# A change to a kernel

A Trainium2 kernel in Tile for eight cores. Each change is traced through the code before it is run; then its result is given, and at the end why.

## The inputs

From the reference program:

~~~python
D_MODEL = 1024
BATCH = 1
SEQ = 512
DEPTH = 2
N_MEM = 256
HEAD_DIM = 64
ROPE_DIM = HEAD_DIM // 4
ROPE_THETA = 500000.0
RMS_EPS = 1e-6
N_TOK_HEADS = 12
N_MEM_HEADS = 4
MIX_WIDTH = (N_TOK_HEADS + N_MEM_HEADS) * HEAD_DIM
MEM_Q = N_MEM_HEADS * HEAD_DIM
D_FF = ((8 * D_MODEL // 3 + 255) // 256) * 256
Q_BLOCK = 128
DSA_KV_RANK = 128
DSA_NOPE = HEAD_DIM - ROPE_DIM
IDX_HEADS = 8
IDX_DIM = 64
DSA_TOPK_MAX = 256
DSA_COLS = [N_TOK_HEADS * HEAD_DIM, DSA_KV_RANK, ROPE_DIM,
            IDX_HEADS * IDX_DIM, IDX_DIM, IDX_HEADS, MEM_Q]
NSA_GROUPS = 2
NSA_HPG = N_TOK_HEADS // NSA_GROUPS
CMP_LEN = 32
CMP_STRIDE = 16
CMP_HIDDEN = 128
SLC_LEN = 64
SLC_TOP_MAX = 16
WIN = 512
NSA_Q_BLOCK = 64
FORCE_SCORE = 1e9
NSA_KV = NSA_GROUPS * HEAD_DIM
NSA_COLS = [N_TOK_HEADS * HEAD_DIM, NSA_KV, NSA_KV, NSA_KV, NSA_KV, NSA_KV, NSA_KV,
            N_TOK_HEADS * 3, MEM_Q]
N_A = (DEPTH + 1) // 2
N_B = DEPTH // 2
kernel_name = "hybrid_dsa_nsa_memory_trunk"
def setup_float32(seed: int = 0) -> dict:
    key = jax.random.key(0)
    ks = jax.random.split(key, 24)
    def w(k, shape, fan_in):
        return jax.random.normal(k, shape, jnp.float32) * fan_in ** -0.5
    def gain(k, shape):
        return 1.0 + 0.02 * jax.random.normal(k, shape, jnp.float32)
    return {
        "x": jax.random.normal(ks[0], (BATCH, SEQ, D_MODEL), jnp.float32),
        "mem": jax.random.normal(ks[1], (BATCH, N_MEM, D_MODEL), jnp.float32),
        "attn_norm": gain(ks[2], (DEPTH, D_MODEL)),
        "mem_norm": gain(ks[3], (DEPTH, D_MODEL)),
        "ffn_norm": gain(ks[4], (DEPTH, D_MODEL)),
        "final_norm": gain(ks[5], (D_MODEL,)),
        "dsa_w_in": w(ks[6], (N_A, D_MODEL, sum(DSA_COLS)), D_MODEL),
        "dsa_ckv_norm": gain(ks[7], (N_A, DSA_KV_RANK)),
        "dsa_w_uk": w(ks[8], (N_A, DSA_KV_RANK, DSA_NOPE), DSA_KV_RANK),
        "dsa_w_uv": w(ks[9], (N_A, DSA_KV_RANK, HEAD_DIM), DSA_KV_RANK),
        "nsa_w_in": w(ks[10], (N_B, D_MODEL, sum(NSA_COLS)), D_MODEL),
        "nsa_cmp_pos_k": 0.1 * jax.random.normal(ks[11], (N_B, CMP_LEN, HEAD_DIM), jnp.float32),
        "nsa_cmp_pos_v": 0.1 * jax.random.normal(ks[12], (N_B, CMP_LEN, HEAD_DIM), jnp.float32),
        "nsa_cmp_k_w1": w(ks[13], (N_B, CMP_LEN * HEAD_DIM, CMP_HIDDEN), CMP_LEN * HEAD_DIM),
        "nsa_cmp_k_w2": w(ks[14], (N_B, CMP_HIDDEN, HEAD_DIM), CMP_HIDDEN),
        "nsa_cmp_v_w1": w(ks[15], (N_B, CMP_LEN * HEAD_DIM, CMP_HIDDEN), CMP_LEN * HEAD_DIM),
        "nsa_cmp_v_w2": w(ks[16], (N_B, CMP_HIDDEN, HEAD_DIM), CMP_HIDDEN),
        "mem_w_kv": w(ks[17], (DEPTH, D_MODEL, 2 * MEM_Q), D_MODEL),
        "w_o": w(ks[18], (DEPTH, MIX_WIDTH, D_MODEL), MIX_WIDTH),
        "ffn_w_in": w(ks[19], (DEPTH, D_MODEL, 2 * D_FF), D_MODEL),
        "ffn_w_down": w(ks[20], (DEPTH, D_FF, D_MODEL), D_FF),
    }
def setup_float32(seed=0):
    import zlib
    import numpy as np
    out = dict(_drawn_inputs(seed))
    spreads = {}
    factors = {'attn_norm': 2.761,
     'mem_norm': 8.0,
     'ffn_norm': 2.759,
     'final_norm': 7.303,
     'dsa_ckv_norm': 8.0,
     'nsa_cmp_pos_k': 8.0,
     'nsa_cmp_pos_v': 8.0}
    for name, (base, spread) in spreads.items():
        noise = np.random.default_rng([zlib.crc32(name.encode()), seed]).standard_normal(out[name].shape)
        drawn = base * np.exp(spread * noise) if base else spread * noise
        out[name] = __import__('jax').numpy.asarray(drawn.astype(out[name].dtype))
    for name, factor in factors.items():
        out[name] = (out[name] * factor).astype(out[name].dtype)
    return out
def setup_inputs():
    return {k: jnp.asarray(v).astype(jnp.bfloat16) for k, v in setup_float32(0).items()}
~~~

## The kernel

This version passes the check below. Parts that the changes do not touch are left out, as marked.

~~~python
import math
import numpy as np
import ml_dtypes
from concourse import mybir
import concourse.bass as bass
from concourse.kernels.custom_comms.mesh import tile_mesh_allgather_device, tile_mesh_alltoall_device
F32 = mybir.dt.float32
BF = mybir.dt.bfloat16
H16 = mybir.dt.float16
ACT = mybir.ActivationFunctionType
ALU = mybir.AluOpType
AX = mybir.AxisListType
# ... lines 13 to 50 left out
def kernel(tc, ins, outs):
    nc = tc.nc
    V, S, P, T, Y = nc.vector, nc.scalar, nc.gpsimd, nc.tensor, nc.sync
# ... lines 54 to 58 left out
    d_jm = nc.inline_tensor((np.arange(96)[:, None] % 6 == np.arange(6)[None, :]).astype(np.float32), name="jm")
    d_rot = nc.inline_tensor(n_rot, name="rot")
    d_idf = nc.inline_tensor(eye, name="idf")
    rows = np.arange(768)
# ... lines 63 to 68 left out
    with tc.sbuf_pool(name="sb", bufs=1) as sb, tc.sbuf_pool(name="rot", bufs=2) as rot, tc.sbuf_pool(name="rot3", bufs=3) as rot3, \
# ... lines 70 to 75 left out
        def px(shape, dt=F32):
            return ps1.tile(shape, dt, name="x", tag="x")
        def pt(shape, dt=F32):
            return ptile("t", shape, dt)
        def pS(shape=(128, 512)):
            return ps4.tile(list(shape), F32, name="S", tag="S")
        def sbt(name, shape, dt=F32, tag=None):
            return sb.tile(shape, dt, name=name, tag=tag or name)
        warm = sbt("warm", [1, 2])
        V.memset(warm[:], 0.0)
        S.activation(out=warm[:], in_=warm[:], func=ACT.Exp)
# ... lines 87 to 93 left out
        S.dma_start(out=idf[:], in_=d_idf[:])
        load_x(Y, 0)
        S.dma_start(out=gall[0:16, :], in_=ins["attn_norm"].rearrange("a (k p) -> (a k) p", p=128))
# ... lines 97 to 102 left out
        S.dma_start(out=tab2[:], in_=d_tab[bass.ds(pid, 1)].rearrange("o u c -> (o u) c"))
# ... lines 104 to 123 left out
        ent = sbt("ent", [128, 384], BF)
# ... lines 125 to 127 left out
        jm = sbt("jm", [96, 6])
        Y.dma_start(out=jm[:], in_=d_jm[:])
        rotm = sbt("rotm", [128, 128], H16)
        Y.dma_start(out=rotm[:], in_=d_rot[:])
        idb = sbt("idb", [128, 128], BF)
        V.tensor_copy(out=idb[:], in_=idf[:])
        idh = sbt("idh", [128, 128], H16)
        V.tensor_copy(out=idh[:], in_=idf[:])
# ... lines 136 to 142 left out
        V.tensor_tensor(out=istk[:], in0=idf[:, 0:64], in1=idf[:, 64:128], op=ALU.add)
# ... lines 144 to 166 left out
        V.tensor_copy(out=gT[:, 0:16], in_=gps[:])
# ... lines 168 to 170 left out
        V.tensor_tensor(out=xgf[:], in0=xps[:], in1=gbc(0, 64), op=ALU.mult)
        xhl = sbt("xhl", [128, 8, 128], BF)
        S.copy(out=xhl[:, :, 0:64], in_=xgf[:])
        V.tensor_tensor(out=xhl[:, :, 64:128], in0=xgf[:], in1=xhl[:, :, 0:64], op=ALU.subtract)
        ss0 = sbt("ss0", [64, 1])
        junk = sbt("junk", [128, 1024], BF)
        S.activation(out=junk[0:64, :], in_=xt[:], func=ACT.Square, accum_out=ss0[:])
        V.tensor_scalar(out=ss0[:], in0=ss0[:], scalar1=1.0 / 1024, scalar2=EPS, op0=ALU.mult, op1=ALU.add)
# ... lines 179 to 181 left out
        V.tensor_scalar(out=rs8[:], in0=rs0[0:64, :], scalar1=0.125, scalar2=None, op0=ALU.mult)
        xT = sbt("xT0", [128, 8, 64], F32, "xr0")
        S.copy(out=xT[:], in_=xps[:])
        x16 = sbt("x16", [128, 8, 64], H16)
        V.tensor_copy(out=x16[:], in_=xgf[:])
# ... lines 187 to 191 left out
        for k in range(8):
            T.matmul(p1[:, 144:216], lhsT=xhl[:, k, :], rhs=w0[:, k, 1424:1496], start=k == 0, stop=k == 7)
        for k in range(8):
            T.matmul(p1[:, 0:144], lhsT=xhl[:, k, :], rhs=w0[:, k, 768:912], start=k == 0, stop=k == 7)
        c1 = sbt("c1", [64, 216])
        comb(c1[:], p1[:], 216, "c1t")
        V.tensor_scalar(out=c1[:], in0=c1[:], scalar1=rs0[:], scalar2=None, op0=ALU.mult)
        rope(V, c1[:, 144:208].unsqueeze(1), c1[:, 144:208].unsqueeze(1), 1, "rki")
        ks = sbt("ks", [64, 2, 2, 64], H16)
        kin_ = c1[:, 144:208].unsqueeze(1).to_broadcast([64, 2, 64])
        S.copy(out=ks[:, 0], in_=kin_)
        V.tensor_tensor(out=ks[:, 1], in0=kin_, in1=ks[:, 0], op=ALU.subtract)
        kps = pt([128, 2, 64], H16)
# ... lines 205 to 207 left out
        V.tensor_copy(out=kiT[:], in_=kps[:].rearrange("p a t -> p (a t)"))
        kiAll = sbt("kiAll", [128, 8, 128], H16)
        tile_mesh_allgather_device(tc, kiAll[:], kiT[:], "R p f -> S p R f", replica_groups=GROUPS)
        gps2 = pt([128, 56], BF)
        T.transpose(gps2[:], gall[:], idb[0:56, 0:56])
        S.copy(out=gT[:, 16:56], in_=gps2[:, 16:56])
        ssm = sbt("ssm", [128, 2])
        for a in range(2):
            S.activation(out=junk[:], in_=memt[:, a, :], func=ACT.Square, accum_out=ssm[:, a:a + 1])
        rsm = sbt("rsm", [128, 2])
        P.tensor_scalar(out=rsm[:], in0=ssm[:], scalar1=1.0 / 1024, scalar2=EPS, op0=ALU.mult, op1=ALU.add)
        rsqrt(rsm[:], rsm[:], 2)
        Dm = sbt("Dm", [128, 2, 128], H16)
        for a in range(2):
            S.activation(out=Dm[:, a, :], in_=idf[:], func=ACT.Copy, scale=rsm[:, a:a + 1])
        memT = sbt("memT", [128, 8, 256], H16, "hA0")
        for kk in range(4):
# ... lines 225 to 228 left out
            S.copy(out=memT[:, 2 * kk:2 * kk + 2, :], in_=mp[:])
# ... lines 230 to 233 left out
        V.tensor_scalar(out=sg[:], in0=c1[:, 208:216], scalar1=0.0, scalar2=2.0, op0=ALU.is_ge, op1=ALU.mult)
        V.tensor_scalar(out=sg[:], in0=sg[:], scalar1=-1.0, scalar2=None, op0=ALU.add)
        wabs = sbt("wabs", [64, 8])
        V.scalar_tensor_tensor(out=wabs[:], in0=c1[:, 208:216], scalar=8 ** -0.5 * 64 ** -0.5, in1=sg[:], op0=ALU.mult, op1=ALU.mult)
        V.tensor_scalar(out=wabs[:], in0=wabs[:], scalar1=rs0[:], scalar2=None, op0=ALU.mult)
        p2 = px([128, 512])
        for k in range(8):
            T.matmul(p2[:], lhsT=xhl[:, k, :], rhs=w0[:, k, 912:1424], start=k == 0, stop=k == 7)
# ... lines 242 to 244 left out
        V.tensor_tensor(out=qi[:], in0=qi[:], in1=wabs[:].unsqueeze(2).to_broadcast([64, 8, 64]), op=ALU.mult)
        qs = sbt("qs", [64, 8, 2, 64], H16)
        S.copy(out=qs[:, :, 0, :], in_=qi[:])
        V.tensor_tensor(out=qs[:, :, 1, :], in0=qi[:], in1=qs[:, :, 0, :], op=ALU.subtract)
        qps = pt([128, 8, 64], H16)
# ... lines 250 to 252 left out
        S.copy(out=qiT[:], in_=qps[:].rearrange("p h d -> p (h d)"))
        wps = pt([128, 8])
# ... lines 255 to 260 left out
        V.tensor_tensor(out=Wd[:], in0=istk[:].unsqueeze(1).to_broadcast([128, 4, 64]), in1=wsel[:].unsqueeze(2).to_broadcast([128, 4, 64]), op=ALU.mult)
        ss2 = sbt("ss2", [64, 1])
        S.activation(out=junk[0:64, 0:128], in_=c1[:, 0:128], func=ACT.Square, accum_out=ss2[:])
        rs2 = sbt("rs2", [64, 1])
        V.tensor_scalar(out=rs2[:], in0=ss2[:], scalar1=1.0 / 128, scalar2=EPS, op0=ALU.mult, op1=ALU.add)
        rsqrt(rs2[:], rs2[:], 1)
        ckn = sbt("ckn", [64, 128], H16)
        V.scalar_tensor_tensor(out=ckn[:], in0=c1[:, 0:128], scalar=rs2[:], in1=gck[:], op0=ALU.mult, op1=ALU.mult)
        cps = pt([128, 64], H16)
        T.transpose(cps[:], ckn[:], idh[0:64, 0:64])
        ckT = sbt("ckT", [128, 64], H16)
        S.copy(out=ckT[:], in_=cps[:])
# ... lines 273 to 275 left out
        V.tensor_copy(out=kv16[:, 16:128], in_=kvp[:])
        rope(V, kv16[:, 0:64].unsqueeze(1), c1[:, 128:144].unsqueeze(1), 1, "rkr")
        kvt = pt([128, 64], H16)
        T.transpose(kvt[:], kv16[:], idh[0:64, 0:64])
        pay = sbt("pay", [128, 64], H16)
        S.copy(out=pay[:], in_=kvt[:])
        kvAll = sbt("kvAll", [128, 8, 64], H16)
        tile_mesh_allgather_device(tc, kvAll[:], pay[:], "R p f -> S p R f", replica_groups=GROUPS)
        mq = px([128, 256])
# ... lines 285 to 287 left out
        S.copy(out=kvm[:], in_=mq[:])
# ... lines 289 to 291 left out
        V.tensor_scalar(out=cb[:], in0=posr2[0:64, 0:512], scalar1=tab[:, 32:33], scalar2=NEG, op0=ALU.is_gt, op1=ALU.mult)
        cb2 = sbt("cb2", [128, 256])
        V.tensor_scalar(out=cb2[:], in0=posr2[:, 0:256], scalar1=tab2[:, 33:34], scalar2=NEG, op0=ALU.is_gt, op1=ALU.mult)
# ... lines 295 to 297 left out
        for hp in range(4):
            lp = pS()[:]
            T.matmul(lp, lhsT=qiT[:, 128 * hp:128 * hp + 128], rhs=kin1, start=True, stop=False)
            T.matmul(lp, lhsT=qiT[:, 128 * hp:128 * hp + 128], rhs=kin2, start=False, stop=True)
            r = rot3.tile([128, 2, 512], H16, name="R%d" % hp, tag="npT" if hp % 2 else "npp")
            S.activation(out=r[:, 0], in_=lp, func=ACT.Relu)
            V.scalar_tensor_tensor(out=r[:, 1], in0=lp, scalar=0.0, in1=r[:, 0], op0=ALU.max, op1=ALU.subtract)
            R.append(r)
        hps = [po([128, 256]), px([128, 256])]
        for half in range(2):
            b = 64 * half
            for hp in range(4):
                for a in range(2):
                    T.matmul(hps[half][b:b + 64, :], lhsT=Wd[:, hp, :], rhs=R[hp][:, a, 256 * half:256 * half + 256], start=hp + a == 0, stop=hp + a == 4)
        sc2 = sbt("sc2", [128, 256])
        for half in range(2):
            b = 64 * half
            V.tensor_tensor(out=sc2[b:b + 64, :], in0=hps[half][b:b + 64, :], in1=cb2[b:b + 64, :], op=ALU.add)
        sps = pt([64, 512])
        for hp in range(4):
            for a in range(2):
                T.matmul(sps[:], lhsT=Wd[:, hp, :], rhs=R[hp][:, a], start=hp + a == 0, stop=hp + a == 4)
        sp1 = sbt("sp1", [64, 512], F32, "xgf")
        S.copy(out=sp1[:], in_=sps[:])
        sc = cb
        P.tensor_tensor(out=sc[:], in0=sp1[:], in1=cb[:], op=ALU.add)
# ... lines 324 to 336 left out
        S.activation(out=q16[:, 0:512], in_=p3[0][0:64, :], func=ACT.Identity, scale=rs8[:])
        S.activation(out=q16[:, 512:1024], in_=p3[1][0:64, :], func=ACT.Identity, scale=rs8[:])
        qh = q16[:, 0:768].rearrange("p (h d) -> p h d", d=64)
        rope(P, qh, qh, 12, "rq")
        qtp = pt([64, 12, 64], H16)
# ... lines 342 to 344 left out
        S.copy(out=qT[:], in_=qtp[:].rearrange("d h t -> d t h"))
        qTf = qT[:].rearrange("d t h -> d (t h)")
        def mem_values(l):
            vm = sbt("vm%d" % l, [128, 2, 4, 64], H16)
            vp = pt([128, 2, 4, 64], H16)
# ... lines 350 to 352 left out
            S.copy(out=vm[:], in_=vp[:])
# ... lines 354 to 357 left out
        def u_reduce(u):
            n, nk, nr = u["n"], u["nk"], u["rows"]
            u["mn"] = rot3.tile([128, 2], F32, name="amn")
            V.tensor_reduce(out=u["mn"][0:nr, 0:n], in_=u["sp"][0:nr, 0:n * nk].rearrange("p (m k) -> p m k", m=n), axis=AX.X, op=ALU.max, negate=True)
        def u_exp(u):
            n, nk, nr = u["n"], u["nk"], u["rows"]
            u["pp"] = rot3.tile([128, 512], H16, name="npp", tag="npp")
            u["ls"] = rot3.tile([128, 2], F32, name="als")
            for m in range(n):
                S.activation(out=u["pp"][0:nr, nk * m:nk * m + nk], in_=u["sp"][0:nr, nk * m:nk * m + nk], func=ACT.Exp, bias=u["mn"][0:nr, m:m + 1], accum_out=u["ls"][0:nr, m:m + 1])
        def u_diag(u):
            n, nr = u["n"], u["rows"]
# ... lines 370 to 372 left out
            for m in range(n):
                D = u["D"][0:nr, m, 0:nr]
                if u.get("shadow"):
                    S.activation(out=D, in_=idh[0:nr, 0:nr], func=ACT.Copy, scale=rl[0:nr, m:m + 1])
                elif u["gate"]:
                    P.tensor_scalar(out=D, in0=idh[0:nr, 0:nr], scalar1=rl[0:nr, m:m + 1], scalar2=u["gate"][m], op0=ALU.mult, op1=ALU.mult)
                else:
                    V.tensor_scalar(out=D, in0=idh[0:nr, 0:nr], scalar1=rl[0:nr, m:m + 1], scalar2=None, op0=ALU.mult)
        def u_T(u):
            n, nk, nr = u["n"], u["nk"], u["rows"]
            u["tp"] = pt([128, 4, 128])
            for b in range(n * nk // 128):
                T.matmul(u["tp"][:, b, 0:nr], lhsT=u["pp"][0:nr, 128 * b:128 * b + 128], rhs=u["D"][0:nr, 128 * b // nk, 0:nr], start=True, stop=True)
        def u_copy(u, eng):
# ... lines 387 to 393 stand in the diff
            for i in range(min(3, n)):
# ... lines 395 to 413 stand in the diff
                if k >= 2:
                    units[k - 2]["pv"](units[k - 2]["pT"])
                for f in extras.get(k, ()):
                    f()
            for k in (n - 2, n - 1):
                units[k]["pv"](units[k]["pT"])
        def mem_units(l, qm, oT, vm):
            b0 = 64 * l
            mo = []
            def unit(pr):
# ... lines 424 to 426 left out
                def pv(pT):
                    if pr == 0:
                        mo.append(po([128, 2, 128]))
                    for c in range(2):
                        T.matmul(mo[0][:, pr, :], lhsT=vm[:, c, 2 * pr:2 * pr + 2, :].rearrange("p a d -> p (a d)"), rhs=pT[:, c, :], start=c == 0, stop=c == 1)
                    if pr == 1:
                        for half in range(2):
                            b = 64 * half
                            S.copy(out=oT[b:b + 64, 6:8, :], in_=mo[0][b:b + 64, :, b:b + 64])
                return {"n": 1, "nk": 256, "rows": 128, "scores": scores, "pv": pv, "gate": None}
            return [unit(0), unit(1)]
        oT0 = sbt("oT0", [128, 8, 64], H16)
        vm0 = mem_values(0)
        mqt = pt([64, 4, 64], H16)
# ... lines 441 to 443 left out
        S.copy(out=qm0[:], in_=mqt[:])
        vm1 = mem_values(1)
        def gate(dst, src):
            P.tensor_copy(out=dst, in_=src)
# ... lines 448 to 450 left out
        def load_wo(l, after):
# ... lines 452 to 454 left out
            wo.append(w)
        def load_ffn(l, after):
# ... lines 457 to 468 left out
            wg.append(g)
            wd.append(d)
# ... lines 471 to 479 left out
        for kv, nm in enumerate(("k", "v")):
            Y.dma_start(out=w2[:, kv, :], in_=ins["nsa_cmp_%s_w2" % nm][0])
            Y.dma_start(out=pe[:, kv, :], in_=ins["nsa_cmp_pos_%s" % nm][0])
        def load_w1(after):
            for kv in range(2):
                gate(w1[0:1, kv, 0, 0:1], after)
            for kv, nm in enumerate(("k", "v")):
                Y.dma_start(out=w1[:, kv], in_=ins["nsa_cmp_%s_w1" % nm][0].rearrange("(q p) h -> p q h", p=128))
# ... lines 488 to 492 left out
        HS = (slice(0, 32), slice(32, 64))
        def rstd(sq, n, nm, pp=px):
            sp = pp([64, 1])
            for k in range(8):
                T.matmul(sp[0:n, :], lhsT=sq[:, k, :], rhs=onesb[:], start=k == 0, stop=k == 7)
            rs = sbt(nm + "rs", [64, 1])
            V.tensor_scalar(out=rs[0:n, :], in0=sp[0:n, :], scalar1=1.0 / 1024, scalar2=EPS, op0=ALU.mult, op1=ALU.add)
            rsqrt(rs[0:n, :], rs[0:n, :], 1)
            return rs
        def gained(out, xT, gi):
            V.tensor_tensor(out=out, in0=xT, in1=gbc(gi, 32), op=ALU.mult)
        def warmup(src, rhs, n):
            wp = pt([64, 512])
# ... lines 506 to 516 stand in the diff
            xa = sbt(nm + "xa", [128, 8, 32], F32, "xa%d" % h)
            V.tensor_tensor(out=xa[:], in0=xin, in1=pp[:], op=ALU.add)
            n = 256 + 64 * h
            hT = rsn[l] if h else sbt(nm + "h", [128, n], BF, "fh0")
            gained(hT[:, 0:256].rearrange("p (k t) -> p k t", t=32), xa[:], 4 + l)
            hA = sbt("hA%d%d" % (l, h), [128, 8, n], BF, "hA%d" % h)
            tile_mesh_allgather_device(tc, hA[:], hT[:], "R p f -> S p R f", replica_groups=GROUPS)
            sq = sbt(nm + "sq", [128, 8, 32], BF, "nsq%d" % h)
            S.activation(out=sq[:], in_=xa[:], func=ACT.Square)
            pq = pt
            dg = sbt(nm + "dg", [32, 32], F32, "fdg%d" % h)
            def scales():
                r1 = rstd(sq, 32, nm, pq)
                V.tensor_scalar(out=dg[:], in0=idf[0:32, 0:32], scalar1=r1[0:32, :], scalar2=None, op0=ALU.mult)
                if h:
                    rs0A = sbt("rs0A%d" % l, [128, 8, 32], F32, "cb2")
                    V.tensor_tensor(out=rs0A[:], in0=hA[:, :, 256:288], in1=hA[:, :, 288:320], op=ALU.add)
                    rsA = sbt("rsA%d" % l, [128, 8, 32], F32, "sc2")
                    rsv[l] = [rs0A[:], rsA[:]]
            def spread():
                rs = pq([128, 32])
                T.matmul(rs[:], lhsT=onesf[0:32, :], rhs=dg[:], start=True, stop=True)
                if h:
                    r128 = sbt("r128%d" % l, [128, 32], F32, "r128")
                    S.copy(out=r128[:], in_=rs[:])
                    tile_mesh_allgather_device(tc, rsv[l][1], r128[:], "R p f -> S p R f", replica_groups=GROUPS)
                else:
                    hN = sbt("f%d1h" % l, [128, 320], BF, "fh1")
                    S.copy(out=hN[:, 256:288], in_=rs[:])
# ... lines 546 to 549 left out
            elif defer:
                late0.append(lambda: (scales(), spread()))
# ... lines 552 to 556 left out
        late0 = []
        rsn = [None, None]
        rsv = [None, None]
        def ffn(l, sts, between=None):
# ... lines 561 to 571 left out
            def evac(h, c):
# ... lines 573 to 578 left out
                S.activation(out=th[0:n], in_=gr[0:n], func=ACT.Tanh, scale=0.5)
# ... lines 580 to 582 left out
                V.scalar_tensor_tensor(out=act[h][0:n, c, :].rearrange("p (r t) -> p r t", t=32), in0=th[0:n], scalar=1.0, in1=ur[0:n], op0=ALU.add, op1=ALU.mult)
            def down(h):
                part = sbt("part%d%d" % (l, h), [128, 8, 8, 32], BF, ("part", "part2")[h])
                for mm in range(4):
                    dp = (px if mm % 2 else po)([128, 2, 256])
# ... lines 588 to 592 left out
                    src = dp[:].rearrange("p q (s u) -> p s q u", u=32)
                    (S.copy if mm % 2 else V.tensor_copy)(out=part[:, :, 2 * mm:2 * mm + 2, :], in_=src)
# ... lines 595 to 597 left out
            def recv(h):
                yp = pt([128, 8, 32])
                for r in range(8):
                    T.matmul(yp[:].rearrange("p k t -> p (k t)"), lhsT=idb[:], rhs=sent[h][1][:, r, :], start=r == 0, stop=r == 7)
                xb = sbt("xb%d%d" % (l, h), [128, 8, 32], F32, "xb%d" % h)
                V.tensor_tensor(out=xb[:], in0=sts[h][0][:], in1=yp[:], op=ALU.add)
                return xb
# ... lines 605 to 627 left out
        vp = pt([128, 4, 64], H16)
        for i in range(4):
            T.transpose(vp[:, i], vN[64:128, i].rearrange("d r p -> d (r p)"), idh[64:128, 64:128])
        S.copy(out=Vd[:], in_=vp[:].unsqueeze(2).to_broadcast([128, 4, 2, 64]))
# ... lines 632 to 634 left out
        V.tensor_scalar(out=mc0[:], in0=posr2[0:64, 0:128], scalar1=tab[:, 32:33], scalar2=NEG, op0=ALU.is_gt, op1=ALU.mult)
        st = [None, None]
        def dsa_unit(i, s):
            nk = 128 * i + 128
            cols = slice(192 * i + 96 * s, 192 * i + 96 * s + 96)
# ... lines 640 to 642 left out
            def pv(pT):
                if s == 0 and i % 2 == 0:
                    OO.append(po([128, 2, 2, 96]))
                for b in range(i + 1):
                    T.matmul(OO[i // 2][:, i % 2, s, :], lhsT=Vd[:, b].rearrange("p a d -> p (a d)"), rhs=pT[:, b, 0:96], start=b == 0, stop=b == i)
            return {"n": 1, "nk": nk, "rows": 96, "scores": scores, "pv": pv, "gate": None}
        def dsa_half(h):
            Of = OO[h][:].rearrange("p a s n -> p (a s n)")
            for par in range(2):
# ... lines 652 to 658 stand in the diff
        run(shadow, dve=lambda k: False)
        mvp = pt([64, 128])
        T.matmul(mvp[:], lhsT=idf[64:128, 64:128], rhs=m8[64:128, :], start=True, stop=True)
        mg = sbt("mg", [64, 128])
        V.tensor_tensor(out=mg[:], in0=mvp[:], in1=m8[0:64, ::-1], op=ALU.max)
        thr = sbt("thr", [64, 1])
        V.tensor_reduce(out=thr[:], in_=mg[:], axis=AX.X, op=ALU.min)
        V.tensor_scalar(out=thr[:], in0=thr[:], scalar1=-1e29, scalar2=None, op0=ALU.max)
        Mb = sbt("Mb", [64, 512], BF)
        V.tensor_scalar(out=Mb[:], in0=sc[:], scalar1=thr[:], scalar2=NEG, op0=ALU.is_lt, op1=ALU.mult)
        run([dsa_unit(i, s) for i in (1, 2, 3) for s in range(2)], {3: [lambda: dsa_half(0)]})
        dsa_half(1)
        load_w1(st[1][1][0:1, 0, 0, 0:1])
        rc = sbt("rc", [128, 2, 8, 10], H16)
        for kv in range(2):
            for half in range(2):
                pp = pt([128, 32], BF)
                T.transpose(pp[64 * half:64 * half + 64, :], pe[:, kv, :], idb[0:32, 0:32])
                for ab in range(2):
                    S.copy(out=rc[64 * half:64 * half + 64, kv, :, 8 + ab],
                           in_=pp[64 * half:64 * half + 64, :].rearrange("d (ab p h) -> d ab p h", ab=2, h=2)[:, ab, :, half])
        mcb = sbt("mcb", [128, 544], BF)
        V.tensor_scalar(out=mcb[:], in0=posr2[:], scalar1=tab2[:, 32:33], scalar2=NEG, op0=ALU.is_gt, op1=ALU.mult)
        ENGINES = {mybir.EngineType.PE, mybir.EngineType.Activation, mybir.EngineType.DVE}
        with tc.manual_schedule(engines=ENGINES):
            x0, last, fin0 = ffn(0, st, lambda rcv: load_wn(rcv[0:1, 0, 0:1]))
            warmup(last[0][:, 0, 0, :], wd[0][:, 0, 0:512], 12)
        def layer1():
            hn = sbt("hn", [128, 8, 64], H16)
            sq1 = sbt("sq1", [128, 8, 64], BF)
            xb.append(x0)
            for h in range(2):
                if h:
                    xb.append(fin0())
                gained(hn[:, :, HS[h]], xb[h][:], 1)
                S.activation(out=sq1[:, :, HS[h]], in_=xb[h][:], func=ACT.Square)
            def projT(dst, cols, src):
                for k in range(8):
                    T.matmul(dst, lhsT=cols(k), rhs=src[:, k, :], start=k == 0, stop=k == 7)
            def wcol(lo, n):
                return lambda k: wn[:, k, lo:lo + n]
# ... lines 700 to 702 left out
            kvp1 = pt([128, 4, 64])
            qc = [pS(), pS()]
            mr = [pS(), pS()]
            ccv = mr[1][:, 0:128].rearrange("p (a t) -> p a t", t=64)
            for b in range(4):
                projT(kvp1[:, b, :], wcol(1024 + 128 * b, 128), hn)
            rb = px([128, 64])
            T.matmul(rb[:], lhsT=onesf[:], rhs=dg[:], start=True, stop=True)
            for c in range(4):
                projT(qc[c // 3][:, 64 * (c % 3):64 * (c % 3) + 64], wcol(128 * c, 128), hn)
            rsB = sbt("rsB", [128, 64])
            S.copy(out=rsB[:], in_=rb[:])
            def bc(ap, n):
                return ap.unsqueeze(1).to_broadcast([128, n, 64])
            pay1 = sbt("pay1", [128, 4, 64], H16)
            V.tensor_tensor(out=pay1[:], in0=kvp1[:], in1=bc(rsB[:], 4), op=ALU.mult)
            hn2 = sbt("hn2", [128, 8, 64], H16)
            P.tensor_tensor(out=hn2[:], in0=hn[:], in1=bc(rsB[:], 8), op=ALU.mult)
            payk = pay1[:].rearrange("p (b x) t -> p b x t", x=2)[:, :, 0]
            kr = pt([128, 2, 64])
            T.matmul(kr[:], lhsT=rotm[:], rhs=payk, start=True, stop=True)
            for c in range(4, 6):
                projT(qc[c // 3][:, 64 * (c % 3):64 * (c % 3) + 64], wcol(128 * c, 128), hn)
# ... lines 726 to 729 left out
            qw = sbt("qw", [128, 64, 6], H16)
            for g in range(2):
                for par in range(2):
                    S.copy(out=qw[64 * g:64 * g + 64].rearrange("p t (c q) -> p q c t", q=2)[:, par],
                           in_=qc[g][64 * par:64 * par + 64, 0:192].rearrange("p (c t) -> p c t", t=64))
            ta = sbt("rka1", [128, 2, 64])
            V.tensor_tensor(out=ta[:], in0=payk, in1=bc(tabT[:, 0], 2), op=ALU.mult)
            tb = sbt("rkb1", [128, 2, 64])
            V.tensor_tensor(out=tb[:], in0=kr[:], in1=bc(tabT[:, 1], 2), op=ALU.mult)
            V.tensor_tensor(out=payk, in0=ta[:], in1=tb[:], op=ALU.add)
            kvA = sbt("kvA", [128, 8, 256], H16, "rcv")
# ... lines 741 to 754 stand in the diff
            qa = sbt("rqa1", [128, 64, 6], F32, "xgf")
            V.tensor_tensor(out=qa[:], in0=qw[:], in1=qb(tabR[:, 0]), op=ALU.mult)
            qs_ = sbt("rqb1", [128, 64, 6], F32, "junk")
            V.tensor_tensor(out=qs_[:], in0=mr[0][:, 0:384].rearrange("p (t j) -> p t j", j=6), in1=qb(tabR[:, 1]), op=ALU.mult)
# ... lines 759 to 784 stand in the diff
                for ab in range(2):
# ... lines 786 to 798 stand in the diff
                b0 = 64 * g
                cols = slice(96 * i, 96 * i + 96)
                T.matmul(dst, lhsT=qTr[b0:b0 + 64, cols], rhs=kvn[b0:b0 + 64, 2 * br, 0:i + 1], start=True, stop=False)
                T.matmul(dst[:, 128 * i:128 * i + 128], lhsT=ent[b0:b0 + 64, cols], rhs=mcb[b0:b0 + 64, 128 * i:128 * i + 128], start=False, stop=True)
# ... lines 803 to 808 stand in the diff
                    for br in range(2):
                        nsa_score(sp[0:96, nk * br:nk * br + nk], g, i, br)
                def pv(pT):
                    if i == 0 and g == 0:
                        OG.append(po([128, 2, 2, 96]))
                    for br in range(2):
                        nsa_pv(pT, br * (i + 1), g, i, br)
                return {"n": 2, "nk": nk, "rows": 96, "scores": scores, "pv": pv, "gate": [grow[:, i, g, 1 + br:2 + br] for br in range(2)]}
            def nsa_unit(g, i, br):
                nk = 128 * i + 128
                def scores(sp):
                    nsa_score(sp[0:96, 0:nk], g, i, br)
                def pv(pT):
# ... lines 822 to 827 stand in the diff
            def values(br):
                vp = pt([128, 4, 128], H16)
                for i in range(4):
                    T.transpose(vp[:, i], vN1[:, br, i].rearrange("d r p -> d (r p)"), idh[:])
                for hh in range(2):
                    src = vp[:, 2 * hh:2 * hh + 2].rearrange("p i (g d) -> p (i g) d", g=2).unsqueeze(2).to_broadcast([128, 4, 2, 64])
                    dst = Vn[:, br, 2 * hh:2 * hh + 2].rearrange("p i g a d -> p (i g) a d")
# ... lines 835 to 841 stand in the diff
            P.memset(pre[:], 0.0)
            def cmp_pre():
                ab = ABA[:].rearrange("p r (kv ab c) -> p r kv ab c", kv=2, ab=2)
                lo = ab[:, :, :, 0, 0:8].rearrange("p r kv m -> p kv m r")
                hi = ab[:, :, :, 1, 0:8].rearrange("p r kv m -> p kv m r")
                V.tensor_tensor(out=pre[:, :, :, 0:7], in0=lo[:, :, :, 0:7], in1=hi[:, :, :, 1:8], op=ALU.add)
# ... lines 848 to 854 stand in the diff
                V.tensor_tensor(out=gx[:], in0=pf, in1=pf, op=ALU.mult)
                gxs["gx"], gxs["pf"] = gx, pf
            def cmp_gx1():
                gx, pf = gxs["gx"], gxs["pf"]
                V.tensor_scalar(out=gx[:], in0=gx[:], scalar1=0.044715, scalar2=1.0, op0=ALU.mult, op1=ALU.add)
                V.tensor_tensor(out=gx[:], in0=gx[:], in1=pf, op=ALU.mult)
            def cmp_act():
                S.activation(out=gxs["gx"][:], in_=gxs["gx"][:], func=ACT.Tanh, scale=math.sqrt(2 / math.pi))
            def cmp_gy():
                gx, pf = gxs["gx"], gxs["pf"]
                gy = sbt("gy", [128, 2, 2, 32], H16)
                V.scalar_tensor_tensor(out=gy[:].rearrange("p a g c -> p a (g c)"), in0=gx[:], scalar=1.0, in1=pf, op0=ALU.add, op1=ALU.mult)
                gxs["gy"] = gy
            kcT = sbt("kcT", [128, 2, 31], H16)
            P.memset(kcT[:], 0.0)
            def cmp_kv():
                gy = gxs["gy"]
                vcd = sbt("vcd", [31, 2, 2, 64], H16)
                kq = px([128, 160])
# ... lines 874 to 877 left out
                for g in range(2):
                    S.activation(out=kcT[64 * g:64 * g + 64, g, :], in_=kq[64 * g:64 * g + 64, 0:31], func=ACT.Copy, scale=0.5)
                S.activation(out=vcd[:], in_=kq[0:31, 32:160].rearrange("p (g d) -> p g d", g=2).unsqueeze(2).to_broadcast([31, 2, 2, 64]), func=ACT.Copy, scale=0.5)
                gxs["k"], gxs["v"] = kcT, vcd
            pcT = sbt("pcT", [31, 2, 4, 96], H16)
# ... lines 883 to 887 left out
            def cmp_scores():
                css.append(px([128, 8, 32]))
                for g in range(2):
                    for i in range(4):
                        cols = slice(96 * i, 96 * i + 96)
                        T.matmul(css[0][0:96, 4 * g + i, 0:31], lhsT=qTc[:, cols], rhs=kcT[:, g, :], start=True, stop=False)
                        T.matmul(css[0][0:96, 4 * g + i, 0:31], lhsT=ent[:, cols], rhs=mcb[:, 512:543], start=False, stop=True)
            def cmp_max():
                V.tensor_reduce(out=mn[:], in_=css[0][0:96, :, 0:31], axis=AX.X, op=ALU.max, negate=True)
                V.tensor_scalar(out=mn[:], in0=mn[:], scalar1=1e29, scalar2=None, op0=ALU.min)
            def cmp_sub():
                V.tensor_tensor(out=pc[:], in0=css[0][0:96, :, 0:31], in1=mn[:].unsqueeze(2).to_broadcast([96, 8, 31]), op=ALU.add)
            def cmp_exp():
                S.activation(out=pc[:], in_=pc[:], func=ACT.Exp)
            def cmp_sum():
                V.tensor_reduce(out=ls[:], in_=pc[:], axis=AX.X, op=ALU.add)
                V.tensor_scalar(out=ls[:], in0=ls[:], scalar1=1e-30, scalar2=None, op0=ALU.max)
            def cmp_rec():
                V.reciprocal(out=ls[:], in_=ls[:])
                V.tensor_tensor(out=ls[:].rearrange("p (g i) -> p g i", g=2), in0=grow[:, :, :, 0].rearrange("p i g -> p g i"), in1=ls[:].rearrange("p (g i) -> p g i", g=2), op=ALU.mult)
            def cmp_norm():
                V.tensor_tensor(out=ph[:], in0=pc[:], in1=ls[:].unsqueeze(2).to_broadcast([96, 8, 31]), op=ALU.mult)
            def cmp_T():
                tcp = px([31, 8, 96], H16)
# ... lines 912 to 951 stand in the diff
            layer1()
        def final(h, xf):
            sq = sbt("fin%dsq" % h, [128, 8, 32], BF, "nsq%d" % h)
            S.activation(out=sq[:], in_=xf[:], func=ACT.Square)
            yg = sbt("yg%d" % h, [128, 8, 32], H16)
            gained(yg[:], xf[:], 6)
            yp = pt([32, 8, 128], H16)
            for k in range(8):
# ... lines 960 to 962 left out
            S.activation(out=y[:, 0:512], in_=yp[:, 0:4].rearrange("p k d -> p (k d)"), func=ACT.Copy, scale=rsf[0:32, :])
# ... lines 964 to 969 left out
        with tc.manual_schedule(engines=ENGINES):
            x0, last, fin1 = ffn(1, st1)
            final(0, x0)
            final(1, fin1())
~~~

## The check

Each version is built for the chip and then run in the instruction-level simulator with its race detector on. The run must end, and the outputs must be finite and agree with the reference within bounds. A version can fail by a data race, a semaphore race, a deadlock, NaN or inf, wrong values, a read of memory that it has not written, or a refusal by the build. The simulator fills memory that was never written with NaN and refuses most reads of bytes that still belong to an earlier tile. Tile gives a tile its slot at its first write; tiles of one tag take their slots in the order in which the code first writes them, while other ready work may be reordered; a deadlock over slots is found when the kernel is built.

## Change 1, to the kernel above

~~~diff
--- before.py
+++ after.py
@@ -387,7 +387,7 @@
             nb, nr = u["n"] * u["nk"] // 128, u["rows"]
             u["pT"] = rot3.tile([128, 4, 128], H16, name="npT", tag="npT")
             eng(out=u["pT"][:, 0:nb, 0:nr], in_=u["tp"][:, 0:nb, 0:nr])
-        def run(units, extras={}, first={}, dve=lambda k: k % 3 == 2):
+        def run(units, extras={}, first={}, dve=lambda k: k % 3 == 2, begin=None):
             n = len(units)
             for i in range(min(4, n)):
                 u_scores(units[i])
@@ -395,19 +395,21 @@
                 u_reduce(units[i])
                 if i < 2:
                     u_exp(units[i])
+            if begin:
+                begin()
             u_diag(units[0])
             for f in extras.get(-1, ()):
                 f()
             for k in range(n):
                 u_T(units[k])
-                for f in first.get(k, ()):
-                    f()
                 if k + 1 < n:
                     u_diag(units[k + 1])
                 if k + 3 < n:
                     u_reduce(units[k + 3])
                 if k + 2 < n:
                     u_exp(units[k + 2])
+                for f in first.get(k, ()):
+                    f()
                 u_copy(units[k], V.tensor_copy if dve(k) else S.copy)
                 if k + 4 < n:
                     u_scores(units[k + 4])
@@ -506,11 +508,13 @@
             m = src.shape[-1]
             for _ in range(n):
                 T.matmul(wp[0:m, 0:rhs.shape[-1]], lhsT=src, rhs=rhs, start=True, stop=True)
-        def mix(l, h, oT, xin, defer=False, before=None):
-            pp = px([128, 8, 32])
-            for m in range(8):
+        def out_proj(l, h, oT, ms=range(8), pp=None):
+            pp = pp or px([128, 8, 32])
+            for m in ms:
                 for kk in range(8):
                     T.matmul(pp[:, m, :], lhsT=wo[l][:, kk, 128 * m:128 * m + 128], rhs=oT[:, kk, HS[h]], start=kk == 0, stop=kk == 7)
+            return pp
+        def mix(l, h, pp, xin, defer=False, before=None):
             if before:
                 before()()
             nm = "f%d%d" % (l, h)
@@ -652,7 +656,7 @@
                 b = 64 * par
                 src = Of[b:b + 64, :].rearrange("d (t hp q) -> d hp t q", hp=6, q=2)[:, :, :, par]
                 (S.copy if par else V.tensor_copy)(out=oT0[b:b + 64, 0:6, HS[h]], in_=src)
-            st[h] = mix(0, h, oT0, xT[:, :, HS[h]])
+            st[h] = mix(0, h, out_proj(0, h, oT0), xT[:, :, HS[h]])
         shadow = mem_units(0, qm0, oT0, vm0) + [dsa_unit(0, 0), dsa_unit(0, 1)]
         for u in shadow:
             u["shadow"] = True
@@ -741,14 +745,14 @@
             tile_mesh_allgather_device(tc, kvA[:], pay1[:].rearrange("p b t -> p (b t)"), "R p f -> S p R f", replica_groups=GROUPS)
             def qb(ap):
                 return ap.unsqueeze(2).to_broadcast([128, 64, 6])
+            for kv in range(2):
+                projT(ccv[:, kv], wcol(768 + 128 * kv, 128), hn2)
+            T.matmul(mr[0][:, 0:384], lhsT=rotm[:], rhs=qw[:].rearrange("p t j -> p (t j)"), start=True, stop=True)
             for c in range(2):
                 projT(mr[1][:, 128 + 64 * c:192 + 64 * c], wcol(1572 + 128 * c, 128), hn2)
-            for kv in range(2):
-                projT(ccv[:, kv], wcol(768 + 128 * kv, 128), hn2)
             gp = pt([64, 36])
             for k in range(8):
                 T.matmul(gp[:], lhsT=hn2[:, k, :], rhs=wn[:, k, 1536:1572], start=k == 0, stop=k == 7)
-            T.matmul(mr[0][:, 0:384], lhsT=rotm[:], rhs=qw[:].rearrange("p t j -> p (t j)"), start=True, stop=True)
             qTc_ = sbt("qTc", [128, 64, 6], H16)
             P.tensor_tensor(out=qTc_[:], in0=qw[:], in1=qb(rsB8[:]), op=ALU.mult)
             qTr_ = sbt("qTr", [128, 64, 6], H16)
@@ -759,26 +763,18 @@
             V.tensor_tensor(out=qTr_[:], in0=qa[:], in1=qs_[:], op=ALU.add)
             qTc = qTc_[:].rearrange("p t j -> p (t j)")
             qTr = qTr_[:].rearrange("p t j -> p (t j)")
-            qm1 = sbt("qm1", [128, 4, 64], H16)
-            qmv_ = qm1[64:128].rearrange("p (c q) t -> p q c t", q=2)
-            for par in range(2):
-                S.activation(out=qmv_[:, par], in_=mr[1][64 * par:64 * par + 64, 128:256].rearrange("p (c t) -> p c t", t=64), func=ACT.Copy, scale=0.125)
             for kv in range(2):
                 for half in range(2):
                     for g in range(2):
                         src = ccv[64 * g:64 * g + 64, kv].rearrange("d (i p h) -> d p i h", i=4, h=2)[:, :, :, half]
                         S.copy(out=rc[64 * half:64 * half + 64, kv, :, 4 * g:4 * g + 4], in_=src)
+            qm1 = sbt("qm1", [128, 4, 64], H16)
+            qmv_ = qm1[64:128].rearrange("p (c q) t -> p q c t", q=2)
+            for par in range(2):
+                S.activation(out=qmv_[:, par], in_=mr[1][64 * par:64 * par + 64, 128:256].rearrange("p (c t) -> p c t", t=64), func=ACT.Copy, scale=0.125)
             gsb = sbt("gsb", [64, 36], H16)
             S.activation(out=gsb[:], in_=gp[:], func=ACT.Tanh, scale=0.5)
             V.tensor_scalar(out=gsb[:], in0=gsb[:], scalar1=0.5, scalar2=0.5, op0=ALU.mult, op1=ALU.add)
-            gw = pt([96, 4, 2, 6, 3])
-            for i in range(4):
-                T.matmul(gw[:, i].rearrange("p g j b -> p (g j b)"), lhsT=ent[0:64, 96 * i:96 * i + 96], rhs=gsb[:], start=True, stop=True)
-            gm = sbt("gm", [96, 4, 2, 3, 6])
-            V.tensor_tensor(out=gm[:].rearrange("p i g b j -> p (i g) b j"), in0=gw[:].rearrange("p i g j b -> p (i g) b j"),
-                            in1=jm[:].unsqueeze(1).unsqueeze(1).to_broadcast([96, 8, 3, 6]), op=ALU.mult)
-            grow = sbt("grow", [96, 4, 2, 3])
-            V.tensor_reduce(out=grow[:].rearrange("p i g b -> p (i g b)"), in_=gm[:].rearrange("p i g b j -> p (i g b) j"), axis=AX.X, op=ALU.add)
             oT1 = sbt("oT1", [128, 8, 64], H16)
             ap_ = px([128, 2, 2, 10])
             for kv in range(2):
@@ -786,13 +782,11 @@
                     for q in range(8):
                         T.matmul(ap_[:, kv, ab, :], lhsT=w1[:, kv, 8 * ab + q, :], rhs=rc[:, kv, q, :], start=q == 0, stop=q == 7)
             AB = sbt("AB", [128, 2, 2, 10])
-            V.tensor_copy(out=AB[:], in_=ap_[:])
+            S.copy(out=AB[:], in_=ap_[:])
             ABA = sbt("ABA", [128, 8, 40], F32, "qit")
             tile_mesh_allgather_device(tc, ABA[:], AB[:].rearrange("p a b c -> p (a b c)"), "R p f -> S p R f", replica_groups=GROUPS)
             load_wo(1, ABA[0:1, 0, 0:1])
             load_ffn(1, ABA[0:1, 0, 0:1])
-            bia = sbt("bia", [128, 2])
-            V.tensor_tensor(out=bia[:], in0=AB[:, :, 0, 8], in1=AB[:, :, 1, 9], op=ALU.add)
             kvn = kvA[:].rearrange("d r (b i p) -> d b i r p", b=4, i=4)
             OG = []
             def nsa_score(dst, g, i, br):
@@ -803,6 +797,16 @@
             def nsa_pv(pT, n, g, i, br):
                 for b in range(i + 1):
                     T.matmul(OG[i // 2][:, g, i % 2, :], lhsT=Vn[:, br, b, g].rearrange("p a d -> p (a d)"), rhs=pT[:, n + b, 0:96], start=br + b == 0, stop=br == 1 and b == i)
+            grow = sbt("grow", [96, 4, 2, 3])
+            def gates():
+                gw = pt([96, 4, 2, 6, 3])
+                for i in range(4):
+                    T.matmul(gw[:, i].rearrange("p g j b -> p (g j b)"), lhsT=ent[0:64, 96 * i:96 * i + 96], rhs=gsb[:], start=True, stop=True)
+                gm = sbt("gm", [96, 4, 2, 3, 6])
+                V.tensor_tensor(out=gm[:].rearrange("p i g b j -> p (i g) b j"), in0=gw[:].rearrange("p i g j b -> p (i g) b j"),
+                                in1=jm[:].unsqueeze(1).unsqueeze(1).to_broadcast([96, 8, 3, 6]), op=ALU.mult)
+                V.tensor_reduce(out=grow[:].rearrange("p i g b -> p (i g b)"), in_=gm[:].rearrange("p i g b j -> p (i g b) j"), axis=AX.X, op=ALU.add)
+                V.tensor_copy(out=vN1[:, 0], in_=kvA[:, :, 64:128].rearrange("d r (i p) -> d i r p", i=4))
             def nsa_pair(g, i):
                 nk = 128 * i + 128
                 def scores(sp):
@@ -822,6 +826,9 @@
                     if g == 0 and i == 2 and br == 0:
                         OG.append(po([128, 2, 2, 96]))
                     nsa_pv(pT, 0, g, i, br)
+                    if (g, i, br) == (1, 3, 0):
+                        for gg in range(2):
+                            oc_mm(OG[1][:, gg].rearrange("d a n -> d (a n)"), gg, 1, False)
                 return {"n": 1, "nk": nk, "rows": 96, "scores": scores, "pv": pv, "gate": [grow[:, i, g, 1 + br:2 + br]]}
             Vn = sbt("Vn", [128, 2, 4, 2, 2, 64], H16, "rcv2")
             vN1 = sbt("vN1", [128, 2, 4, 8, 16], H16, "qs")
@@ -835,7 +842,6 @@
                     (S.copy if hh else V.tensor_copy)(out=dst, in_=src)
             units = [nsa_pair(0, 0), nsa_pair(1, 0), nsa_pair(0, 1), nsa_pair(1, 1)] + mem_units(1, qm1, oT1, vm1)
             units += [nsa_unit(g, i, br) for i in (2, 3) for g in range(2) for br in range(2)]
-            V.tensor_copy(out=vN1[:, 0], in_=kvA[:, :, 64:128].rearrange("d r (i p) -> d i r p", i=4))
             S.copy(out=vN1[:, 1], in_=kvA[:, :, 192:256].rearrange("d r (i p) -> d i r p", i=4))
             gxs = {}
             pre = sbt("pre", [128, 2, 8, 8])
@@ -848,7 +854,9 @@
                 V.tensor_tensor(out=pre[:].rearrange("p kv (g i) r -> p kv g i r", g=2)[:, :, :, 0:3, 7],
                                 in0=lo.rearrange("p kv (g i) r -> p kv g i r", g=2)[:, :, :, 0:3, 7],
                                 in1=hi.rearrange("p kv (g i) r -> p kv g i r", g=2)[:, :, :, 1:4, 0], op=ALU.add)
+            bia = sbt("bia", [128, 2])
             def cmp_gx0():
+                V.tensor_tensor(out=bia[:], in0=AB[:, :, 0, 8], in1=AB[:, :, 1, 9], op=ALU.add)
                 pf = pre[:].rearrange("p kv m r -> p kv (m r)")
                 V.tensor_tensor(out=pf, in0=pf, in1=bia[:].unsqueeze(2).to_broadcast([128, 2, 64]), op=ALU.add)
                 gx = sbt("gx", [128, 2, 64])
@@ -912,40 +920,39 @@
                 for a in range(8):
                     T.transpose(tcp[:, a, :], ph[:, a, :], idh[0:96, 0:96])
                 S.copy(out=pcT[:].rearrange("p g i n -> p (g i) n"), in_=tcp[:])
-            oS = sbt("oS", [128, 1, 6, 64], F32, "xhl")
-            def nsa_evac(h):
+            oS = sbt("oS", [128, 6, 64], F32, "xhl")
+            def nsa_rows(t, par):
+                return t[64 * par:64 * par + 64].rearrange("d g (t hp q) -> d g hp t q", hp=3, q=2)[..., par]
+            def nsa_heads(t, h, par):
+                return t[64 * par:64 * par + 64, 0:6, HS[h]].rearrange("d (g hp) t -> d g hp t", g=2)
+            def nsa_evac(dst, h):
                 for par in range(2):
-                    b = 64 * par
-                    for g in range(2):
-                        src = OG[h][b:b + 64, g].rearrange("d a n -> d (a n)").rearrange("d (t hp q) -> d hp t q", hp=3, q=2)[:, :, :, par]
-                        V.tensor_copy(out=oS[b:b + 64, 0, 3 * g:3 * g + 3, HS[h]], in_=src)
-            def nsa_oc(h):
+                    V.tensor_copy(out=nsa_heads(dst, h, par), in_=nsa_rows(OG[h][:].rearrange("d g a n -> d g (a n)"), par))
+            def oc_mm(dst, g, h, start):
+                T.matmul(dst, lhsT=gxs["v"][:, g].rearrange("p a d -> p (a d)"),
+                         rhs=pcT[:, g, 2 * h:2 * h + 2, :].rearrange("p a n -> p (a n)"), start=start, stop=True)
+            def nsa_oc0():
                 oc = px([128, 2, 192])
                 for g in range(2):
-                    T.matmul(oc[:, g], lhsT=gxs["v"][:, g].rearrange("p a d -> p (a d)"),
-                             rhs=pcT[:, g, 2 * h:2 * h + 2, :].rearrange("p a n -> p (a n)"), start=True, stop=True)
-                return oc
-            def nsa_add(h, oc, og=None):
+                    oc_mm(oc[:, g], g, 0, True)
+                oc0.append(oc)
+            def nsa_add0():
                 for par in range(2):
-                    b = 64 * par
-                    for g in range(2):
-                        def rows(t):
-                            return t[b:b + 64, g].rearrange("d (t hp q) -> d hp t q", hp=3, q=2)[:, :, :, par]
-                        hs = (slice(b, b + 64), slice(3 * g, 3 * g + 3), HS[h])
-                        other = oS[hs[0], 0, hs[1], hs[2]] if og is None else rows(og[:].rearrange("d g a n -> d g (a n)"))
-                        V.tensor_tensor(out=oT1[hs], in0=other, in1=rows(oc), op=ALU.add)
+                    V.tensor_tensor(out=nsa_heads(oT1, 0, par), in0=nsa_heads(oS, 0, par), in1=nsa_rows(oc0[0], par), op=ALU.add)
             oc0 = []
-            oC = sbt("oC", [128, 2, 192], F32, "junk")
-            first = {3: [cmp_pre], 4: [cmp_gx0], 5: [cmp_gx1], 6: [cmp_act], 7: [cmp_gy], 10: [cmp_sub], 12: [cmp_norm], 13: [lambda: nsa_add(0, oc0[0])]}
+            def mix0():
+                st1[0] = mix(1, 0, out0[0], xb[0][:], defer=True)
+            out0 = []
+            first = {2: [cmp_pre], 3: [cmp_gx0, cmp_gx1], 4: [cmp_act, cmp_gy], 5: [lambda: nsa_evac(oS, 0)], 8: [cmp_sub], 10: [cmp_norm], 11: [nsa_add0]}
             extras = {
-                0: [lambda: values(0)], 1: [lambda: values(1)], 5: [lambda: nsa_evac(0)], 7: [cmp_kv], 8: [cmp_scores], 9: [cmp_max],
-                10: [cmp_exp], 11: [cmp_sum, cmp_rec], 12: [cmp_T, lambda: oc0.append(nsa_oc(0))],
-                13: [lambda: S.copy(out=oC[:], in_=nsa_oc(1)[:])],
+                0: [lambda: values(0)], 1: [lambda: values(1)], 4: [cmp_kv], 6: [cmp_scores], 7: [cmp_max],
+                8: [cmp_exp], 9: [cmp_sum, cmp_rec], 10: [cmp_T, nsa_oc0],
+                11: [lambda: out0.append(out_proj(1, 0, oT1, range(4)))],
+                12: [lambda: out_proj(1, 0, oT1, range(4, 8), out0[0]), mix0],
             }
-            run(units, extras, first)
-            nsa_add(1, oC, OG[1])
-            st1[0] = mix(1, 0, oT1, xb[0][:], defer=True)
-            st1[1] = mix(1, 1, oT1, xb[1][:], before=late0.pop)
+            run(units, extras, first, begin=gates)
+            nsa_evac(oT1, 1)
+            st1[1] = mix(1, 1, out_proj(1, 1, oT1), xb[1][:], before=late0.pop)
         st1 = [None, None]
         xb = []
         with tc.manual_schedule(engines=ENGINES):
~~~

### Trace

1. The hunks in order:
 - `run`: gains `begin`, called before `u_diag(units[0])`. The `first` hooks move from just after `u_T` to after `u_exp`, still ahead of `u_copy`.
 - `mix` is split into `out_proj` (PSUM tag "x", [128, 8, 32] fp32 = 1 KiB) and `mix` taking `pp`.
 - `dsa_half`: calls both parts.
 - Layer 1 projections: `ccv` and the `rotm` matmul move earlier; `qm1` copies move after the `rc` copies.
 - The `gw`/`gm`/`grow` block becomes `gates()`, which also takes the `vN1[:, 0]` copy.
 - The `AB` evacuation goes from VectorE to ScalarE; `bia` moves into `cmp_gx0`.
 - `nsa_unit.pv`: at `(1, 3, 0)`, `oc_mm` accumulates into `OG[1]`.
 - `oS` drops a dimension; `nsa_evac`, `nsa_oc0` and `nsa_add0` are rewritten.
 - The `first`/`extras` tables are renumbered; half 0's output projection moves into the run.

2. `begin=gates`: `u["gate"]` holds views of `grow`, now declared before the units but written in `gates()`. The first reader is `u_diag(units[0])`. In the new `run`, `begin()` stands directly above that call, so the write is issued first. `vN1` is created after the text of `gates` but before `run(...)`, and its first reader is `values(0)` at `extras[0]`, later still. `gsb`, `jm` and `ent` are written earlier under the same names. These reads have their writers.

3. The projections: the `rotm` matmul reads `qw`, filled by the `S.copy` loop above it. `ccv` and the `qm1` source both lie in `mr[1]`: columns 0:128 and 128:256. Their groups run one after another, each finished before the next starts, so a bank-wide clear by a later start harms no open sum. Both copies out come after those matmuls. The reorder keeps every producer ahead of its consumer.

4. The `AB` copy on ScalarE reads PSUM fp32 and writes SBUF fp32, which is legal. `bia` is now computed in `cmp_gx0` from `AB`, ahead of the add that reads it. Closed by the order of those two statements.

5. Tag "x", understood from `ps1.tile(... tag="x")`. Order of tiles inside the run: `kq` (k=4), `css` (6), `tcp` (10), `oc` (10), `out0` (11). `css` is last read by `cmp_sub` at `first[8]`, before `tcp`. `tcp` is copied out inside `cmp_T`. `oc` is read by `nsa_add0` at `first[11]`, before `out_proj` at `extras[11]`. `out0` is filled at 11 and 12 and read by `mix0` at 12. No tile of this tag has its last read after the next one's first write.

6. The units are numbered: 0 is pair (0,0), 1 is (1,0), 2 is (0,1), 3 is (1,1); 4 and 5 are memory units; 6 to 9 are i=2 and 10 to 13 are i=3. So n=14. Unit 12 is (1,3,0) and 13 is (1,3,1).

7. One trip k of `run` after the change: `u_T(k)`, `u_diag(k+1)`, `u_reduce(k+3)`, `u_exp(k+2)`, the `first[k]` hooks, `u_copy(k)`, `u_scores(k+4)`, then `units[k - 2]["pv"]`, then the `extras[k]` hooks. First trips: k=0 and 1 do no pv. k=2 does the pv of unit 0, which allocates `OG[0]` through `po([128, 2, 2, 96])`. k=3 does unit 1, k=4 unit 2, k=5 unit 3. Last trip: k=13 does unit 11, and units 12 and 13 follow the loop.

8. Is `OG[0]` complete when evacuated? The old table had `5: [lambda: nsa_evac(0)]` in `extras`, so it ran after unit 3's pv at k=5. The new one has `5: [lambda: nsa_evac(oS, 0)]` in `first`. Hooks of `first[5]` are issued before `units[3]["pv"]` in that same trip.

9. What has been written by then: unit 0 wrote `OG[0][:, 0, 0, :]`, unit 1 `OG[0][:, 1, 0, :]`, unit 2 `OG[0][:, 0, 1, :]`. Unit 3, with g=1 and i=1, is the only writer of `OG[0][:, 1, 1, :]`: per partition, fp32 columns 288 to 383, bytes 1152 to 1535 of the tile. `nsa_evac` reads `OG[0][:].rearrange("d g a n -> d g (a n)")` through `nsa_rows`, which for each parity takes both g, all 192 columns split (t, hp, q) as 32 × 3 × 2. With g=1, t from 16 to 31 covers exactly those unwritten 96 columns.

10. Could scheduling repair it? Dependencies come from the order of the trace: a read traced before a write gives the later write a wait on the read, not the reverse. The evacuation therefore precedes unit 3's matmuls. The tile already has its slot from unit 0's write, so the build has nothing to wait for. The columns hold either never-written PSUM or bytes left by an earlier tile of that bank; a read of either is refused or returns NaN. The finding does not depend on timing.

11. The accumulation at unit 12: `nsa_pv` starts with `start=br + b == 0`, so unit 12's first matmul starts a group in `OG[1]`. The tile is 2·2·96·4 = 1536 bytes, one bank. The Trainium skill's PSUM page says that a starting matmul clears the written bits of the whole 2 KiB bank on the quadrants written, and that a non-starting one overwrites where the bit is clear. After unit 12 only columns 288:384 have bits set. `oc_mm(..., False)` for gg=0 then covers columns 0:192, all clear, and overwrites the finished sums of units 6, 7, 10 and 11. For gg=1 columns 192:288 are overwritten and 288:384 are added to. Heads of group 0 in half 1 would lose their selected and window attention: a second fault, giving finite wrong values on a chip.

12. The rest: `pcT` comes from `cmp_T` at k=10 and `gxs["v"]` from `cmp_kv` at k=4, both before `nsa_oc0`. `cmp_kv` at `extras[4]` follows `cmp_gy` at `first[4]`. `oT1` heads 6:8 come from the memory units' pv at k=7, before `out_proj` at 11. `wo[1]` is traced as loaded before the run. The three-dimensional `oS` keeps 6·64·4 = 1536 bytes per partition, as before.

13. Ranking: the read in step 9 is met at k=5 on every schedule; the lost sums of step 11 come only after the loop. The forecast is that the simulator stops at the copy of `OG[0]` into `oS`, reading the quarter of that tile that unit 3 has not yet written.

Verdict before the run: it reads memory that it has not written, or goes out of bounds (chance of passing: 3 in 100).

### Result

The version read memory that it had not written, or went out of bounds.

~~~text
concourse.bass_interp.WorkerFailure: Worker process crashed during simulation: 1 (exit code 1), 2 (exit code 1), 3 (exit code 1), 4 (exit code 1), 5 (exit code 1), 6 (exit code 1), 7 (exit code 1), 8 (exit code 1)
Worker 1 raised RuntimeError: Attempt to read data for psum tensor o_1708 (id: 105) accessed memory that's potentially conflicting with
- o_1265 (line 75, id: 78)
~~~

## Trying a fix

Steps 8 to 10 found it: o_1708 is `OG[0]`, copied at `first[5]` before unit 3 writes its last quarter, whose bytes still belong to o_1265. The copy must follow that pv, so `first[6]`. Step 11's lost sums in `OG[1]` need written bits kept set, so one bank-wide zero start.

~~~diff
--- before.py
+++ after.py
@@ -797,5 +797,5 @@
             def nsa_pv(pT, n, g, i, br):
                 for b in range(i + 1):
-                    T.matmul(OG[i // 2][:, g, i % 2, :], lhsT=Vn[:, br, b, g].rearrange("p a d -> p (a d)"), rhs=pT[:, n + b, 0:96], start=br + b == 0, stop=br == 1 and b == i)
+                    T.matmul(OG[i // 2][:, g, i % 2, :], lhsT=Vn[:, br, b, g].rearrange("p a d -> p (a d)"), rhs=pT[:, n + b, 0:96], start=i < 2 and br + b == 0, stop=br == 1 and b == i)
             grow = sbt("grow", [96, 4, 2, 3])
             def gates():
@@ -826,4 +826,5 @@
                     if g == 0 and i == 2 and br == 0:
                         OG.append(po([128, 2, 2, 96]))
+                        T.matmul(OG[1][:].rearrange("p g a n -> p (g a n)"), lhsT=ent[0:64, 0:128], rhs=kcT[0:64, 1, 0:24].unsqueeze(1).to_broadcast([64, 16, 24]), start=True, stop=False)
                     nsa_pv(pT, 0, g, i, br)
                     if (g, i, br) == (1, 3, 0):
@@ -944,5 +945,5 @@
                 st1[0] = mix(1, 0, out0[0], xb[0][:], defer=True)
             out0 = []
-            first = {2: [cmp_pre], 3: [cmp_gx0, cmp_gx1], 4: [cmp_act, cmp_gy], 5: [lambda: nsa_evac(oS, 0)], 8: [cmp_sub], 10: [cmp_norm], 11: [nsa_add0]}
+            first = {2: [cmp_pre], 3: [cmp_gx0, cmp_gx1], 4: [cmp_act, cmp_gy], 6: [lambda: nsa_evac(oS, 0)], 8: [cmp_sub], 10: [cmp_norm], 11: [nsa_add0]}
             extras = {
                 0: [lambda: values(0)], 1: [lambda: values(1)], 4: [cmp_kv], 6: [cmp_scores], 7: [cmp_max],
~~~

At `first[6]` all four pair units have written `OG[0]`, and the next tile from `po` comes later in that trip. `kcT[0:64, 1, :]` stays zero, so one started matmul zeroes all 384 columns of `OG[1]` and sets their bits; every later matmul adds. New risks are the repeated `rhs` view and adding after `stop=True`. A fault in the early `mix0` could also have been hidden. A pass is more likely than not. Chance of passing: 77 in 100.

The patched version stopped with an error in the simulator.

~~~text
concourse.bass_interp.WorkerFailure: Worker process crashed during simulation: 1 (exit code 1), 2 (exit code 1), 3 (exit code 1), 4 (exit code 1), 5 (exit code 1), 6 (exit code 1), 7 (exit code 1), 8 (exit code 1)
Worker 1 raised RuntimeError: I-1923: start=False matmul into o_1875 outside an open accumulation group in that PSUM bank (none started, already stopped, or the data belongs to another group): missing start=True?
(The other workers' errors are in this exception's `raised`, and on stderr.)
~~~

### A second try, on top of the first

The first fault is gone: o_1708 is no longer named. The first patch fell short in what hid behind it. The message refuses a `start=False` matmul into o_1875, likely `OG[1]`, since only there do the patched lines add outside their own group. The zero matmul opens one group, but unit 7 reaches `br == 1 and b == i` in `nsa_pv` and stops it. Unit 8 then has `i < 2` false, so its first matmul has `start=False` in a stopped bank. The unpatched `oc_mm(..., False)` has the same slip, as it comes after stopped groups. The repair here keeps one group open from the zero matmul through units 6 to 13 and both `oc_mm` calls, then stops it over all 384 columns before `nsa_evac(oT1, 1)` reads them.

~~~diff
--- before.py
+++ after.py
@@ -797,5 +797,5 @@
             def nsa_pv(pT, n, g, i, br):
                 for b in range(i + 1):
-                    T.matmul(OG[i // 2][:, g, i % 2, :], lhsT=Vn[:, br, b, g].rearrange("p a d -> p (a d)"), rhs=pT[:, n + b, 0:96], start=i < 2 and br + b == 0, stop=br == 1 and b == i)
+                    T.matmul(OG[i // 2][:, g, i % 2, :], lhsT=Vn[:, br, b, g].rearrange("p a d -> p (a d)"), rhs=pT[:, n + b, 0:96], start=i < 2 and br + b == 0, stop=i < 2 and br == 1 and b == i)
             grow = sbt("grow", [96, 4, 2, 3])
             def gates():
@@ -831,4 +831,6 @@
                         for gg in range(2):
                             oc_mm(OG[1][:, gg].rearrange("d a n -> d (a n)"), gg, 1, False)
+                    if (g, i, br) == (1, 3, 1):
+                        T.matmul(OG[1][:].rearrange("p g a n -> p (g a n)"), lhsT=ent[0:64, 0:128], rhs=kcT[0:64, 1, 0:24].unsqueeze(1).to_broadcast([64, 16, 24]), start=False, stop=True)
                 return {"n": 1, "nk": nk, "rows": 96, "scores": scores, "pv": pv, "gate": [grow[:, i, g, 1 + br:2 + br]]}
             Vn = sbt("Vn", [128, 2, 4, 2, 2, 64], H16, "rcv2")
@@ -932,5 +934,5 @@
             def oc_mm(dst, g, h, start):
                 T.matmul(dst, lhsT=gxs["v"][:, g].rearrange("p a d -> p (a d)"),
-                         rhs=pcT[:, g, 2 * h:2 * h + 2, :].rearrange("p a n -> p (a n)"), start=start, stop=True)
+                         rhs=pcT[:, g, 2 * h:2 * h + 2, :].rearrange("p a n -> p (a n)"), start=start, stop=start)
             def nsa_oc0():
                 oc = px([128, 2, 192])
~~~

`OG[1]` now has one start and one stop, both over its 384 columns, and nothing reads it between them. `oc_mm` for half 0 passes `start=True`, so it still opens and closes its own groups in tag "x". The closing matmul adds exact zeros. What remains is that the checker may dislike partial writes inside a wider group, and that the untested tail with `mix0` issued inside the run may hide a further fault. Chance of passing: 82 in 100.

The patched version passed the check.

The run confirms both patches together on the simulator; a chip was not tried. The read of `OG[0]` is cured by the later hook, and the lost sums forecast for `OG[1]` are prevented by the first patch's one bank-wide start. The second patch only quiets the simulator's group check: `last_mm` has no observable effect on trn2, and the closing matmul adds zeros, so a chip would compute the same sums without it. The change stays, with the evacuation one trip later and two zero matmuls added. Whether the closing one was needed was not tested alone.

## Why change 1 failed

In one trip `run` issues `first` hooks before the pv and `extras` hooks after it. A read traced ahead of a write gains no wait on it. Before the change, the `extras` position protected the copy of `OG[0]`. This rests on the code's order and the message. A chip would be harmed: stale PSUM values would go into group 1's half 0 outputs (not run).

The second fault has its own rule. By the Trainium skill's PSUM page a start clears the written bits of the whole bank on the quadrants it writes. A later add into columns whose bits are still clear after it overwrites the sums held there. The second message shows that the simulator also refuses `start=False` outside an open group. Before the change, half 1's compressed part had its own PSUM tile and was added by VectorE, so no matmul added into `OG[1]` across groups.

The trace in hindsight. The forecast was right. Steps 8 to 10 decided it. Step 9 is false in one detail: a single parity does not take all 192 columns of each g. `[..., par]` leaves it every other one, 96 on its 64 partitions, so each half of the partitions reads 48 of the 96 unwritten columns. The finding stands, since every value read there is unwritten.

The result settles step 10's "refused or returns NaN" as a refusal over an earlier tile's bytes. The second fault, in step 11, was not reached by the change as it stood, so its lost sums were never shown by a run. The first try replaced its starts and met the simulator's group check, which step 11 did not consider. Whether the change with only its `OG[0]` read repaired would stop at that check or give finite wrong values was not run. Step 12's word on `wo[1]` rests partly on left-out lines of `load_wo`.

To carry over. When a hook moves between two tables of a software-pipelined loop, list which units' writes have been issued at its new place and compare them with every column the hook reads. When a matmul adds to a PSUM bank shared by several groups, check which later `start` has cleared the bits, and whether a `stop` has already closed the group for the simulator.
